# Reworking the opening stage: input tile placement, norm-gain broadcast, engine assignment and the position of the rotary-table build

A Trainium2 kernel in Tile, reviewed for correctness before it was run.

## The reference

~~~python
import jax, jax.numpy as jnp
from jax import lax
import numpy as np
D_MODEL = 1024
BATCH = 1
SEQ = 1024
DEPTH = 1
CHUNK = 64
Q_BLOCK = 128
EPS = 1e-6
MAX_STREAM_OFFSET = 4096
D_RNN = D_MODEL
LRU_BLOCK_W = 256
LRU_BLOCKS = D_RNN // LRU_BLOCK_W
CONV_W = 4
LRU_C = 8.0
MLA_HEADS = 16
V_HEAD = D_MODEL // MLA_HEADS
QK_NOPE = 64
QK_ROPE = 32
QK_HEAD = QK_NOPE + QK_ROPE
Q_LORA = 768
KV_LORA = 256
ROPE_THETA = 10000.0
N_BRANCH = 2
IN_SPLITS = (D_RNN, D_RNN, Q_LORA, KV_LORA, QK_ROPE, N_BRANCH * D_MODEL)
D_IN = sum(IN_SPLITS)
N_GROUPS = 4
EXPERTS_PER_GROUP = 8
N_EXPERTS = N_GROUPS * EXPERTS_PER_GROUP
TOP_K = 2
D_EXPERT = 256
MOE_BLOCK = 128
kernel_name = "hybrid_rglru_mla_hiermoe_block"
def rms_norm(x, g):
    xf = x.astype(jnp.float32)
    y = xf * lax.rsqrt(jnp.mean(xf * xf, axis=-1, keepdims=True) + EPS)
    return (y * g.astype(jnp.float32)).astype(x.dtype)
def causal_conv(x, w, b):
    y = lax.conv_general_dilated(
        x, w[:, None, :].astype(x.dtype), window_strides=(1,),
        padding=[(CONV_W - 1, 0)], dimension_numbers=('NWC', 'WIO', 'NWC'),
        feature_group_count=x.shape[-1])
    return y + b.astype(x.dtype)
def rg_lru(x, wa, ba, wx, bx, lam):
    B, S, _ = x.shape
    xb = x.reshape(B, S, LRU_BLOCKS, LRU_BLOCK_W)
    r = jax.nn.sigmoid((jnp.einsum('bshi,hij->bshj', xb, wa).reshape(B, S, D_RNN) + ba).astype(jnp.float32))
    i = jax.nn.sigmoid((jnp.einsum('bshi,hij->bshj', xb, wx).reshape(B, S, D_RNN) + bx).astype(jnp.float32))
    log_a = -LRU_C * r * jax.nn.softplus(-lam.astype(jnp.float32))
    a = jnp.exp(log_a)
    mult = jnp.sqrt(-jnp.expm1(2.0 * log_a))
    b = mult * (i * x.astype(jnp.float32))
    def combine(left, right):
        a_l, b_l = left
        a_r, b_r = right
        return a_l * a_r, a_r * b_l + b_r
    _, h = lax.associative_scan(combine, (a, b), axis=1)
    return h.astype(x.dtype)
def rope(x, pos):
    half = QK_ROPE // 2
    freq = ROPE_THETA ** (-jnp.arange(half, dtype=jnp.float32) / half)
    ang = pos.astype(jnp.float32)[:, :, None, None] * freq
    cos, sin = jnp.cos(ang), jnp.sin(ang)
    x1 = x[..., :half].astype(jnp.float32)
    x2 = x[..., half:].astype(jnp.float32)
    return jnp.concatenate([x1 * cos - x2 * sin, x1 * sin + x2 * cos], axis=-1).astype(x.dtype)
def chunk_causal_attention(q, k, v):
    B, S, H, _ = q.shape
    scale = QK_HEAD ** -0.5
    outs = []
    for blk in range(S // Q_BLOCK):
        q0 = blk * Q_BLOCK
        k_end = q0 + Q_BLOCK
        qb = q[:, q0:k_end]
        s = jnp.einsum('bqhd,bkhd->bhqk', qb, k[:, :k_end]).astype(jnp.float32) * scale
        q_chunk = (q0 + jnp.arange(Q_BLOCK)) // CHUNK
        k_chunk = jnp.arange(k_end) // CHUNK
        mask = k_chunk[None, :] <= q_chunk[:, None]
        s = jnp.where(mask, s, -jnp.inf)
        p = jax.nn.softmax(s, axis=-1).astype(v.dtype)
        outs.append(jnp.einsum('bhqk,bkhd->bqhd', p, v[:, :k_end]))
    return jnp.concatenate(outs, axis=1).reshape(B, S, H * V_HEAD)
def mla(q_c, kv_c, k_pe, pos, q_a_g, w_uq, kv_a_g, w_ukv, q_norm_g, k_norm_g):
    B, S, _ = q_c.shape
    q = (rms_norm(q_c, q_a_g) @ w_uq).reshape(B, S, MLA_HEADS, QK_HEAD)
    kv = (rms_norm(kv_c, kv_a_g) @ w_ukv).reshape(B, S, MLA_HEADS, QK_NOPE + V_HEAD)
    k_nope, v = kv[..., :QK_NOPE], kv[..., QK_NOPE:]
    k_pe_h = jnp.broadcast_to(k_pe[:, :, None, :], (B, S, MLA_HEADS, QK_ROPE))
    k = jnp.concatenate([k_nope, k_pe_h], axis=-1)
    q = rms_norm(q, q_norm_g)
    k = rms_norm(k, k_norm_g)
    q = jnp.concatenate([q[..., :QK_NOPE], rope(q[..., QK_NOPE:], pos)], axis=-1)
    k = jnp.concatenate([k[..., :QK_NOPE], rope(k[..., QK_NOPE:], pos)], axis=-1)
    return chunk_causal_attention(q, k, v)
def hier_moe(x, wg, bg, we, be, w_gate, w_up, w_down):
    B, S, D = x.shape
    T = B * S
    xt = x.reshape(T, D)
    xf = xt.astype(jnp.float32)
    g_logits = xf @ wg.astype(jnp.float32) + bg.astype(jnp.float32)
    g_prob = jax.nn.softmax(g_logits, axis=-1)
    grp = jnp.argmax(g_logits, axis=-1)
    p_grp = jnp.take_along_axis(g_prob, grp[:, None], axis=1)
    e_logits = (xf @ we.astype(jnp.float32) + be.astype(jnp.float32)).reshape(T, N_GROUPS, EXPERTS_PER_GROUP)
    e_in = jnp.take_along_axis(e_logits, grp[:, None, None], axis=1)[:, 0]
    top_v, top_i = lax.top_k(e_in, TOP_K)
    combine = p_grp * jax.nn.softmax(top_v, axis=-1)
    expert = grp[:, None] * EXPERTS_PER_GROUP + top_i
    A = T * TOP_K
    e_flat = expert.reshape(A)
    tok_flat = jnp.arange(A, dtype=jnp.int32) // TOP_K
    c_flat = combine.reshape(A)
    order = jnp.argsort(e_flat)
    e_sorted = e_flat[order]
    counts = jnp.bincount(e_flat, length=N_EXPERTS)
    padded = (counts + MOE_BLOCK - 1) // MOE_BLOCK * MOE_BLOCK
    starts = jnp.cumsum(counts) - counts
    p_ends = jnp.cumsum(padded)
    p_starts = p_ends - padded
    dest = p_starts[e_sorted] + (jnp.arange(A) - starts[e_sorted])
    P = A + N_EXPERTS * MOE_BLOCK
    n_blk = P // MOE_BLOCK
    tok_pad = jnp.full((P,), T, jnp.int32).at[dest].set(tok_flat[order])
    c_pad = jnp.zeros((P,), jnp.float32).at[dest].set(c_flat[order])
    blk_expert = jnp.clip(jnp.searchsorted(p_ends, jnp.arange(n_blk) * MOE_BLOCK, side='right'), 0, N_EXPERTS - 1)
    x_pad = jnp.concatenate([xt, jnp.zeros((1, D), xt.dtype)], axis=0)[tok_pad].reshape(n_blk, MOE_BLOCK, D)
    def expert_block(args):
        xb, e = args
        hb = jax.nn.silu(xb @ w_gate[e]) * (xb @ w_up[e])
        return hb @ w_down[e]
    y = lax.map(expert_block, (x_pad, blk_expert)).reshape(P, D).astype(jnp.float32) * c_pad[:, None]
    out = jax.ops.segment_sum(y, tok_pad, num_segments=T + 1)[:T]
    return out.astype(x.dtype).reshape(B, S, D)
def setup_inputs(seed: int = 0) -> dict:
    key = jax.random.key(seed)
    ks = jax.random.split(key, 28)
    L = DEPTH
    def nrm(k, shape, s):
        return jax.random.normal(k, shape, jnp.float32) * s
    def gain(k, n):
        return 1.0 + 0.05 * jax.random.normal(k, (L, n), jnp.float32)
    x = jax.random.normal(ks[0], (BATCH, SEQ, D_MODEL), jnp.float32)
    offset = jax.random.randint(ks[1], (BATCH, 1), 0, MAX_STREAM_OFFSET, dtype=jnp.int32)
    positions = offset + jnp.arange(SEQ, dtype=jnp.int32)[None, :]
    a0 = jax.random.uniform(ks[2], (L, D_RNN), jnp.float32, 0.9, 0.999)
    s0 = a0 ** (1.0 / LRU_C)
    lru_lambda = jnp.log(s0) - jnp.log1p(-s0)
    return {
        "x": x,
        "positions": positions,
        "norm_mix_g": gain(ks[3], D_MODEL),
        "w_in": nrm(ks[4], (L, D_MODEL, D_IN), D_MODEL ** -0.5),
        "conv_w": nrm(ks[5], (L, CONV_W, D_RNN), CONV_W ** -0.5),
        "conv_b": nrm(ks[6], (L, D_RNN), 0.02),
        "lru_wa": nrm(ks[7], (L, LRU_BLOCKS, LRU_BLOCK_W, LRU_BLOCK_W), LRU_BLOCK_W ** -0.5),
        "lru_ba": nrm(ks[8], (L, D_RNN), 0.02),
        "lru_wx": nrm(ks[9], (L, LRU_BLOCKS, LRU_BLOCK_W, LRU_BLOCK_W), LRU_BLOCK_W ** -0.5),
        "lru_bx": nrm(ks[10], (L, D_RNN), 0.02),
        "lru_lambda": lru_lambda,
        "q_a_g": gain(ks[11], Q_LORA),
        "w_uq": nrm(ks[12], (L, Q_LORA, MLA_HEADS * QK_HEAD), Q_LORA ** -0.5),
        "kv_a_g": gain(ks[13], KV_LORA),
        "w_ukv": nrm(ks[14], (L, KV_LORA, MLA_HEADS * (QK_NOPE + V_HEAD)), KV_LORA ** -0.5),
        "q_norm_g": gain(ks[15], QK_HEAD),
        "k_norm_g": gain(ks[16], QK_HEAD),
        "w_out": nrm(ks[17], (L, D_MODEL, D_MODEL), D_MODEL ** -0.5),
        "norm_ffn_g": gain(ks[18], D_MODEL),
        "router_group_w": nrm(ks[19], (L, D_MODEL, N_GROUPS), D_MODEL ** -0.5),
        "router_group_b": nrm(ks[20], (L, N_GROUPS), 0.01),
        "router_expert_w": nrm(ks[21], (L, D_MODEL, N_EXPERTS), D_MODEL ** -0.5),
        "router_expert_b": nrm(ks[22], (L, N_EXPERTS), 0.01),
        "w_gate": nrm(ks[23], (L, N_EXPERTS, D_MODEL, D_EXPERT), D_MODEL ** -0.5),
        "w_up": nrm(ks[24], (L, N_EXPERTS, D_MODEL, D_EXPERT), D_MODEL ** -0.5),
        "w_down": nrm(ks[25], (L, N_EXPERTS, D_EXPERT, D_MODEL), D_EXPERT ** -0.5),
    }
def reference(x, positions, norm_mix_g, w_in, conv_w, conv_b, lru_wa, lru_ba, lru_wx, lru_bx,
              lru_lambda, q_a_g, w_uq, kv_a_g, w_ukv, q_norm_g, k_norm_g, w_out, norm_ffn_g,
              router_group_w, router_group_b, router_expert_w, router_expert_b,
              w_gate, w_up, w_down):
    B, S, _ = x.shape
    split_points = np.cumsum(IN_SPLITS)[:-1].tolist()
    h = x
    for l in range(DEPTH):
        u = rms_norm(h, norm_mix_g[l])
        proj = u @ w_in[l]
        x_rnn, g_rnn, q_c, kv_c, k_pe, gate_logits = jnp.split(proj, split_points, axis=-1)
        xa = causal_conv(x_rnn, conv_w[l], conv_b[l])
        ya = rg_lru(xa, lru_wa[l], lru_ba[l], lru_wx[l], lru_bx[l], lru_lambda[l]) * jax.nn.gelu(g_rnn)
        yb = mla(q_c, kv_c, k_pe, positions, q_a_g[l], w_uq[l], kv_a_g[l], w_ukv[l], q_norm_g[l], k_norm_g[l])
        gates = jax.nn.sigmoid(gate_logits.astype(jnp.float32)).reshape(B, S, N_BRANCH, D_MODEL)
        merged = gates[:, :, 0] * ya.astype(jnp.float32) + gates[:, :, 1] * yb.astype(jnp.float32)
        h = h + merged.astype(h.dtype) @ w_out[l]
        h = h + hier_moe(rms_norm(h, norm_ffn_g[l]), router_group_w[l], router_group_b[l],
                         router_expert_w[l], router_expert_b[l], w_gate[l], w_up[l], w_down[l])
    return h
_drawn_inputs = setup_inputs
def setup_inputs(seed=0):
    import zlib
    import numpy as np
    out = dict(_drawn_inputs(seed))
    spreads = {}
    factors = {'lru_ba': 64.0,
     'lru_bx': 59.213,
     'q_a_g': 5.872,
     'kv_a_g': 3.656,
     'q_norm_g': 8.0,
     'k_norm_g': 4.262,
     'router_group_b': 26.309,
     'router_expert_b': 16.453}
    for name, (base, spread) in spreads.items():
        noise = np.random.default_rng([zlib.crc32(name.encode()), seed]).standard_normal(out[name].shape)
        drawn = base * np.exp(spread * noise) if base else spread * noise
        out[name] = __import__('jax').numpy.asarray(drawn.astype(out[name].dtype))
    for name, factor in factors.items():
        out[name] = (out[name] * factor).astype(out[name].dtype)
    return out
~~~

## The kernel before

This version passed the check below.

Parts that the change does not touch are left out, as marked.

~~~python
import math
from collections import deque
from contextlib import ExitStack
import numpy as np
import concourse.bass as bass
from concourse import mybir
from concourse.masks import make_identity
from concourse._compat import with_exitstack
F32 = mybir.dt.float32
F32R = mybir.dt.float32r
BF16 = mybir.dt.bfloat16
I32 = mybir.dt.int32
AF = mybir.ActivationFunctionType
OP = mybir.AluOpType
AX = mybir.AxisListType
PSUM = bass.MemoryType.PSUM
P = 128
T = 1024
D = 1024
NT = T // P
KD = D // P
QL, KVL = 768, 256
H, DN, DR, DV = 16, 64, 32, 64
DQ = DN + DR
NG, EG = 4, 8
NE = NG * EG
DE = 256
EPS = 1e-6
C_X, C_G, C_Q, C_KV, C_PE, C_GA, C_GB = 0, 1024, 2048, 2816, 3072, 3104, 4128
HG = 4
NEG = -1.0e30
OOB = 1 << 20
@with_exitstack
def block_kernel(ctx: ExitStack, tc, a, out):
    nc = tc.nc
    V, S, G, TE = nc.vector, nc.scalar, nc.gpsimd, nc.tensor
    x = a["x"][0]
    w_in = a["w_in"][0]
    def bcast_row(ap1, n):
        return bass.AP(tensor=ap1.tensor, offset=ap1.offset, ap=[[0, P], [1, n]])
    cst = ctx.enter_context(tc.tile_pool(name="cst", bufs=1))
    dram = ctx.enter_context(tc.tile_pool(name="dram", bufs=1, space=bass.MemoryType.DRAM))
    a_d = dram.tile([D, T], F32, name="a_d")
    b_d = dram.tile([D, T], F32, name="b_d")
    q_d = dram.tile([T, H * DQ], F32, name="q_d")
    k_d = dram.tile([H * DN, T], F32, name="k_d")
    pe_d = dram.tile([DR, T], F32, name="pe_d")
    rk_d = dram.tile([H, T], F32, name="rk_d")
    v_d = dram.tile([T, H * DV], F32, name="v_d")
    r_d = dram.tile([H // 2, 4, 512], F32, name="r_d")
    xs = dram.tile([T, D], F32, name="xs")
    table = dram.tile([T * NE, 2], I32, name="table")
    c_d = dram.tile([QL, T], F32, name="c_d")
    h_d = dram.tile([D, T], F32, name="h_d")
    ident = cst.tile([P, P], F32)
    make_identity(nc, ident)
    magic = cst.tile([P, 128], I32)
    G.memset(magic, 0x5F3759DF + 1)
    fold = cst.tile([P, DR], F32)
    ones = cst.tile([P, P], F32)
    G.memset(ones, 1.0)
    def rsqrt(dst, src, shape, pool):
        n = int(np.prod(shape))
        view = lambda t: t if len(shape) == 1 else t.rearrange("p (a b) -> p a b", a=shape[0])
        gi = pool.tile([P, n], I32, tag=f"rsi{n}", name="rs_i")
        tt = pool.tile([P, n], F32, tag=f"rst{n}", name="rs_t")
# ... lines 67 to 69 left out
        if n == 1:
            hs = pool.tile([P, 1], F32, tag="rsh", name="rs_h")
# ... lines 72 to 76 left out
        for it in range(3):
            V.tensor_tensor(t, y, y, op=OP.mult)
            V.scalar_tensor_tensor(t, t, -0.5, src, op0=OP.mult, op1=OP.mult)
            V.scalar_tensor_tensor(dst if it == 2 else y, t, 1.5, y, op0=OP.add, op1=OP.mult)
    def split(hi, lo, src, by=V):
        return S.copy(hi, src), by.tensor_tensor(lo, src, hi.bitcast(F32), op=OP.subtract)
    slots = []
    def add_slots(n, **kw):
        for _ in range(n):
            slots.append(ctx.enter_context(tc.tile_pool(name=f"slot{len(slots)}", bufs=1, reuse_waits="tile", **kw)))
    def new(i, dt=F32):
        return slots[i].tile([P, 1024], dt, tag=f"s{i}", name=f"s{i}")
    add_slots(9)
    up = tc.alloc_tile_pool(name="up", bufs=1, reuse_waits="tile")
    uh = [up.tile([P, KD, 512], F32R, name=f"uh{i}") for i in range(2)]
    ul = [up.tile([P, KD, 512], F32R, name=f"ul{i}") for i in range(2)]
    K4 = KD // 2
    psW = tc.alloc_tile_pool(name="psW", bufs=3, space=PSUM, reuse_waits="tile")
    psA = None
    banks = [0, 4]
    def bank2(nm="ps"):
        banks[0] += 1
        if banks[0] % banks[1] == 0:
            return psW.tile([P, 2, 512], F32, tag="po", name=nm, bufs=1)
        return psW.tile([P, 2, 512], F32, tag="ps", name=nm)
    def bank(nm="ps"):
        return bank2(nm)[:, 0] if psA is None else psA.tile([P, 512], F32, tag="ps", name=nm)
# ... lines 104 to 114 left out
    def unit():
        turn[1] += 1
        return new(3 + turn[1] % 5, F32R)
    begun = {}
    def proj_weights(c0, by=V):
        st = raw_tile().rearrange("p (k f) -> p k f", k=KD)
        nc.sync.dma_start(st, w_in_v[:, :, c0:c0 + P])
        b0 = 3 + 2 * (turn[2] % 3)
        turn[2] += 1
        wh, wl = (new(b0 + n, F32R).rearrange("p (k f) -> p k f", k=KD) for n in range(2))
        split(wh, wl, st, by)
        return wh, wl
    def proj_part(ps, w, hf, sl):
        wh, wl = w
        for n, (l, r) in enumerate(((wh, uh[hf]), (wl, uh[hf]), (wh, ul[hf]))):
            for k in range(KD):
                TE.matmul(ps[:, hf, sl], l[:, k], r[:, k, sl], start=(n == 0 and k == 0), stop=(n == 2 and k == KD - 1))
    def proj_half(ps, w, hf):
        wh, wl = w
        for k in range(KD):
            TE.matmul(ps[:, hf], wh[:, k], uh[hf][:, k], start=(k == 0), stop=False)
            TE.matmul(ps[:, hf], wh[:, k], ul[hf][:, k], start=False, stop=False)
            TE.matmul(ps[:, hf], wl[:, k], uh[hf][:, k], start=False, stop=(k == KD - 1))
    def proj_ft(c0, done):
        if c0 in begun:
            ps, w = begun.pop(c0)
            proj_part(ps, w, 1, slice(256, 512))
        else:
            w = proj_weights(c0)
            ps = bank2()
            proj_half(ps, w, 0)
            proj_half(ps, w, 1)
        done(ps.rearrange("p h t -> p (h t)"))
    ub = {}
    def u_sums(pool):
        for nm in ("t1", "t2", "t3"):
            ub[nm] = tuple(up.tile([P, K4, 512], F32R, name=f"{nm}{q}") for q in "hl")
        for nm, h, k in (("b11", 0, 0), ("b21", 0, K4), ("b22", 1, K4), ("t4", 1, 0)):
            ub[nm] = tuple([t[h][:, k:k + K4] for t in (uh, ul)])
        b12 = ub["t4"]
        f = lambda t, s: t[:, s].bitcast(F32)
        for k in range(0, K4, 2):
            s = slice(k, k + 2)
            tmp = lambda nm: pool.tile([P, 2, 512], F32, tag=nm, name=nm, bufs=1)
            def minus(nm, a, b):
                x, y = tmp(nm), tmp("ty")
                V.tensor_tensor(x, f(a[0], s), f(b[0], s), op=OP.subtract)
                V.tensor_tensor(y, f(a[1], s), f(b[1], s), op=OP.subtract)
                V.tensor_tensor(x, x, y, op=OP.add)
                return x
            def less(nm, a, x):
                y = tmp(nm)
                V.tensor_tensor(y, f(a[0], s), x, op=OP.subtract)
                V.tensor_tensor(y, y, f(a[1], s), op=OP.add)
                return y
            x3 = minus("tx", ub["b22"], b12)
            split(*(t[:, s] for t in ub["t3"]), x3)
            x1 = minus("tz", b12, ub["b11"])
            split(*(t[:, s] for t in ub["t1"]), x1)
            x2 = less("tx", ub["b22"], x1)
            split(*(t[:, s] for t in ub["t2"]), x2)
            x4 = less("tz", ub["b21"], x2)
            split(*(t[:, s] for t in ub["t4"]), x4)
    def pair(c0, o, first, early=False):
        r = []
        for h in range(2):
            r.append(raw_tile().rearrange("p (k f) -> p k f", k=K4))
            nc.sync.dma_start(r[h], w_in_v[:, K4 * h:K4 * h + K4, c0:c0 + 2 * P])
        (a11, a21), (a12, a22) = ((t[:, :, :P], t[:, :, P:]) for t in r)
        s1 = new(8)[:, :512].rearrange("p (k f) -> p k f", k=K4)
        h0, h1_ = slice(0, 512), slice(512, T)
        ps = {}
        def product(a, b, at, go=True):
            w = unit().rearrange("p (q k f) -> p q k f", q=2, k=K4)
            split(w[:, 0], w[:, 1], a)
            if go:
                ps[at] = bank("pw")
            for k in range(K4):
                for n, (l, m) in enumerate(((0, 0), (0, 1), (1, 0))):
                    TE.matmul(ps[at], w[:, l, k], ub[b][m][:, k], start=(go and k == 0 and n == 0),
                              stop=(k == K4 - 1 and n == 2), skip_group_check=True)
        def c11():
            product(a12, "b21", 0, go=False)
            first(o[0][:, h0], ps[0])
        V.tensor_tensor(s1, a21, a22, op=OP.add)
        V.tensor_tensor(a21, a11, a21, op=OP.subtract)
# ... lines 201 to 218 left out
        V.tensor_tensor(o[0][:, h1_], ps[3], o[0][:, h1_], op=OP.add)
    def pair_by(c0, o, func, **kw):
        pair(c0, o, lambda d, ps: S.activation(d, ps, func, **kw))
        S.activation(o[1], o[1], func, **kw)
        S.activation(o[0][:, 512:], o[0][:, 512:], func, **kw)
    rp = tc.alloc_tile_pool(name="rp", bufs=1, side="right", reuse_waits="tile")
    tC = rp.tile([P, 2, NT, DR], F32, name="tC")
    tS = rp.tile([P, 2, NT, DR], F32, name="tS")
    wR = tc.alloc_tile_pool(name="wR", bufs=1, side="right", reuse_waits="tile")
    def rope_tables(w0):
        posi = w0.tile([NT, P], I32, name="posi")
        nc.scalar.dma_start(posi, a["positions"][0].rearrange("(k p) -> k p", p=P))
        posf = w0.tile([NT, P], F32, name="posf")
        V.tensor_copy(posf, posi)
        gqk = w0.tile([P, 2, DQ], F32, name="gqk")
        for i, nm in enumerate(("q_norm_g", "k_norm_g")):
            nc.scalar.dma_start(gqk[:, i, :], bcast_row(a[nm], DQ))
        pp2 = bank("pp2")[:, :NT]
        TE.transpose(pp2, posf, ident[:NT, :NT])
        pos = w0.tile([P, NT], F32, name="pos")
        V.tensor_copy(pos, pp2)
        freq = w0.tile([P, 16], F32, name="freq")
# ... lines 241 to 243 left out
        ang = w0.tile([P, NT, 16], F32, name="ang")
        V.tensor_tensor(ang, pos.unsqueeze(2).to_broadcast([P, NT, 16]),
                        freq.unsqueeze(1).to_broadcast([P, NT, 16]), op=OP.mult)
        ki = w0.tile([P, NT, 16], I32, name="ki")
        V.tensor_scalar(ki, ang, float(1.0 / (2 * math.pi)), None, op0=OP.mult)
        kf = w0.tile([P, NT, 16], F32, name="kf")
# ... lines 250 to 255 left out
        cs = w0.tile([P, 2, NT, 16], F32, name="cs")
        fl = w0.tile([P, NT, 16], F32, name="fl")
        pi = float(np.float32(3.1415925))
        for i in range(2):
            if i == 1:
                V.tensor_scalar(ang, ang, math.pi / 2, None, op0=OP.add)
            for thr, sgn, cmp in ((math.pi, -1.0, OP.is_gt), (-math.pi, 1.0, OP.is_lt)):
                V.tensor_scalar(fl, ang, thr, sgn * 2 * math.pi, op0=cmp, op1=OP.mult)
                V.tensor_tensor(ang, ang, fl, op=OP.add)
            V.tensor_scalar(ang, ang, pi, -pi, op0=OP.min, op1=OP.max)
            S.activation(cs[:, i], ang, AF.Sin)
        for i in range(2):
            g1 = gqk[:, i, DN:DN + 16].unsqueeze(1).to_broadcast([P, NT, 16])
            g2 = gqk[:, i, DN + 16:].unsqueeze(1).to_broadcast([P, NT, 16])
            V.tensor_tensor(tC[:, i, :, :16], cs[:, 1], g1, op=OP.mult)
            V.tensor_tensor(tC[:, i, :, 16:], cs[:, 1], g2, op=OP.mult)
            V.tensor_tensor(tS[:, i, :, 16:], cs[:, 0], g1, op=OP.mult)
            V.scalar_tensor_tensor(tS[:, i, :, :16], cs[:, 0], -1.0, g2, op0=OP.mult, op1=OP.mult)
    with tc.tile_pool(name="wA", bufs=4, side="right", reuse_waits="tile") as wA:
        gmix = wA.tile([P, D], F32, name="gmix", bufs=1)
        xts, rs = {}, {}
        def load_x(i):
            xts[i] = wA.tile([P, D], F32, tag="xt", name="xt")
            nc.sync.dma_start(xts[i], x[i * P:(i + 1) * P, :])
        def prepare(i):
            ss, rs[i] = (wA.tile([P, 1], F32, tag=nm, name=nm) for nm in ("ss", "rs"))
            xns[i] = wA.tile([P, D], F32, tag="xn", name="xn")
            S.activation(xns[i], xts[i], AF.Square, scale=D ** -0.5, accum_out=ss)
            V.tensor_scalar(ss, ss, EPS, None, op0=OP.add)
            rsqrt(rs[i], ss, [1], wA)
        def turn_tile(i, tag):
            xn, r = xns[i], rs[i]
            if i % 2 and i > 3:
                S.activation(xn, xts[i], AF.Copy, scale=r)
                G.tensor_tensor(xn, xn, gmix, op=OP.mult)
            else:
                V.scalar_tensor_tensor(xn, xts[i], r, gmix, op0=OP.mult, op1=OP.mult)
            hh, ii = divmod(i, 4)
            pt = psW.tile([P, 2, 512], F32, tag=tag, name="pt", bufs=1 if tag == "po" else 3)
            pt = pt.rearrange("p h (c t) -> p (h c) t", c=4)
            for k in range(KD):
                TE.transpose(pt[:, k], xn[:, k * P:(k + 1) * P], ident)
            split(uh[hh][:, :, ii * P:(ii + 1) * P], ul[hh][:, :, ii * P:(ii + 1) * P], pt)
        def begin(c0, by):
            begun[c0] = [None, proj_weights(c0, by=by)]
        def start_part(c0, q):
            if begun[c0][0] is None:
                begun[c0][0] = psW.tile([P, 2, 512], F32, tag="ps", name="pp")
            proj_part(*begun[c0], q // 2, slice(256 * (q % 2), 256 * (q % 2) + 256))
        xns = {}
        first = (C_Q, C_Q + P, C_Q + 2 * P)
        load_x(0)
        load_x(1)
        nc.sync.dma_start(gmix, bcast_row(a["norm_mix_g"], D))
        for i in range(2):
            prepare(i)
        begin(first[0], G)
        rope_tables(wR)
        for i in range(2):
            turn_tile(i, "ps")
            load_x(2 + i)
        for i in range(2, 4):
            prepare(i)
        begin(first[1], G)
        begin(first[2], V)
        for i in range(4, NT):
            load_x(i)
        for q in range(3):
            for n, c0 in enumerate(first):
                start_part(c0, q)
                if n < 2:
                    turn_tile(2 * q + 2 + n, "po")
            if q < 2:
                for i in range(2):
                    prepare(2 * q + 4 + i)
    wR.release()
    V.tensor_tensor(fold, ident[:, :DR], ident[:, DR:2 * DR], op=OP.add)
    for g in range(2, 4):
        V.tensor_tensor(fold, fold, ident[:, g * DR:(g + 1) * DR], op=OP.add)
    rows = {}
    prow = cst.tile([P, P], F32)
    G.memset(prow, 0.0)
    r0 = 0
    for nm, n in (("conv_w", 32), ("conv_b", 8), ("lru_ba", 8), ("lru_bx", 8), ("lru_lambda", 8),
                  ("q_a_g", 6), ("kv_a_g", 2), ("norm_ffn_g", 8)):
        src = a[nm][0]
        if nm == "conv_w":
            src = src.rearrange("c (k p) -> (c k) p", p=P)
        else:
            src = src.rearrange("(k p) -> k p", p=P)
        nc.scalar.dma_start(prow[r0:r0 + n, :], src)
        rows[nm] = r0
        r0 += n
    for nm in ("q_norm_g", "k_norm_g"):
# ... lines 350 to 353 left out
    pcol = cst.tile([P, P], F32)
    pp_ = psW.tile([P, 2, 512], F32, tag="po", name="pp", bufs=1)[:, 0, :P]
# ... lines 356 to 359 left out
    sp4 = cst.tile([P, 8], F32)
    nsp4 = cst.tile([P, 8], F32)
    nsp8 = cst.tile([P, 8], F32)
    hba = cst.tile([P, 8], F32)
    hbx = cst.tile([P, 8], F32)
    rq = cst.tile([P, NT], F32)
    rkv = cst.tile([P, NT], F32)
    sspe = cst.tile([P, NT], F32)
    kpeR = cst.tile([P, NT, DR], F32)
    kp = rp.tile([P, NT, DR], F32, name="kp")
    ss4 = rp.tile([P, NT], F32, name="ss4")
    ssq = cst.tile([P, NT, H], F32)
    ssk = cst.tile([P, H, NT], F32)
    halves = cst.tile([P, 62], F32)
    G.memset(halves, 0.0)
    V.tensor_reduce(halves[:, 30:32], ident.rearrange("p (g r) -> p g r", g=2), axis=AX.X, op=OP.add)
    scq = cst.tile([P, NT, H], F32)
    def decay_consts(w0):
        lam = pcol[:, rows["lru_lambda"]:rows["lru_lambda"] + 8]
        ab, z, s1, s2, pl = (w0.tile([P, 8], F32, name=f"dc{i}") for i in range(5))
# ... lines 380 to 397 left out
    def token_sums(sq):
        pss = bank("pss")
        for i in range(NT):
            TE.matmul(pss[:, i:i + 1], sq[:, i * P:(i + 1) * P], ones[:, :1], start=True, stop=True)
        return pss[:, :NT]
    with tc.tile_pool(name="wS", bufs=2, side="right", reuse_waits="tile") as wS:
        sacc = wS.tile([P, T], F32, name="sacc", bufs=1)
        def latent(ft):
            def ev(ps):
                if ft == 0:
                    S.activation(sacc, ps, AF.Square)
                else:
                    sq = wS.tile([P, T], F32, tag="sq", name="sq", bufs=1)
                    S.activation(sq, ps, AF.Square)
                    V.tensor_tensor(sacc, sacc, sq, op=OP.add)
                cq_ = wS.tile([P, T], F32, tag="cq", name="cq")
                S.activation(cq_, ps, AF.Copy, scale=col("q_a_g", ft))
                nc.gpsimd.dma_start(c_d[ft * P:(ft + 1) * P, :], cq_)
            proj_ft(C_Q + P * ft, ev)
# ... lines 417 to 420 left out
        kpT0 = wS.tile([P, T], F32, name="kpT0", bufs=1)
        ps = bank2()
        for hf in range(2):
            for j in range(2):
                for n, r in enumerate((uh, ul)):
                    for g in range(4):
                        TE.matmul(ps[32 * g:32 * g + 32, hf], wpe[:, 2 * g + j], r[hf][:, 2 * g + j].bitcast(F32),
                                  start=(j == 0 and n == 0), stop=(j == 1 and n == 1), tile_position=(0, 32 * g))
        S.copy(kpT0, ps.rearrange("p h t -> p (h t)"))
        u_sums(wS)
        V.tensor_copy(ss4, token_sums(sacc))
        kps = bank("kp").rearrange("p (i d) -> p i d", d=DR)[:, :NT]
        for i in range(NT):
            TE.matmul(kps[:, i], kpT0[:, i * P:(i + 1) * P], fold, start=True, stop=True)
        V.tensor_copy(kp, kps)
    psW.release()
    psA = tc.alloc_tile_pool(name="psS", bufs=8, space=PSUM, reuse_waits="tile")
    with tc.tile_pool(name="wD", bufs=1, side="right", reuse_waits="tile") as wD:
        decay_consts(wD)
        def outs():
            t = wD.tile([P, 2, T + 4], F32, tag="o", name="o", bufs=2)
            return t, [t[:, j, 4:] for j in range(2)]
        ring = lambda nm, dt=F32: wD.tile([P, T], dt, tag="b", name=nm, bufs=6)
        for fp in range(4):
            fs = [2 * fp, 2 * fp + 1]
            c0 = 2 * P * fp
            xr, xo = outs()
            G.memset(xr[:, :, :4], 0.0)
            pair(C_X + c0, xo, S.copy, early=(fp == 0))
            ys, xah, xal = [], [], []
            for j, ft in enumerate(fs):
                y = wD.tile([P, T], F32, tag="y", name="y", bufs=2)
# ... lines 453 to 456 left out
                yh, yl = ring("yh", F32R), ring("yl", F32R)
                split(yh, yl, y)
                ys.append(y)
                xah.append(yh)
                xal.append(yl)
            tb2, tB = outs()
            pair_by(C_GB + c0, tB, AF.Tanh, scale=0.5)
            nc.gpsimd.dma_start(b_d[c0:c0 + 2 * P, :].rearrange("(j p) t -> p j t", p=P), tb2[:, :, 4:])
            lr = raw_tile().rearrange("p (w k f) -> p w k f", w=2, k=2)
            nc.sync.dma_start(lr[:, 0], w_wa[fp].rearrange("(k p) f -> p k f", p=P))
            nc.sync.dma_start(lr[:, 1], w_wx[fp].rearrange("(k p) f -> p k f", p=P))
            lw = [unit().rearrange("p (q k f) -> p q k f", q=2, k=2) for _ in range(2)]
            for w in range(2):
                split(lw[w][:, 0], lw[w][:, 1], lr[:, w])
            ths, pls = [], []
            for j, ft in enumerate(fs):
                for w in range(2):
                    ps = [bank("psl") for _ in range(2)]
                    for hf in range(2):
                        for jj in range(2):
                            for n, (l, r) in enumerate(((0, xah), (0, xal), (1, xah))):
                                TE.matmul(ps[hf], lw[w][:, l, jj, j * P:(j + 1) * P], r[jj][:, hf * 512:(hf + 1) * 512],
                                          start=(jj == 0 and n == 0), stop=(jj == 1 and n == 2))
                    pls.append(ps)
            for j, ft in enumerate(fs):
                ths.append([])
                for w, hb in ((0, hba), (1, hbx)):
                    t = ring("thr" if w == 0 else "thi")
                    for hf in range(2):
                        S.activation(t[:, hf * 512:(hf + 1) * 512], pls[2 * j + w][hf], AF.Tanh, bias=hb[:, ft:ft + 1],
                                     scale=0.5)
                    ths[j].append(t)
            _, tA = outs()
            pair_by(C_GA + c0, tA, AF.Tanh, scale=0.5)
            for j, ft in enumerate(fs):
                av, a2, y, th = ring("av"), ring("a2"), ys[j], ths[j]
                S.activation(av, th[0], AF.Exp, bias=nsp4[:, ft:ft + 1], scale=nsp4[:, ft:ft + 1])
                S.activation(a2, th[0], AF.Exp, bias=nsp8[:, ft:ft + 1], scale=nsp8[:, ft:ft + 1])
                S.activation(th[0], th[0], AF.Tanh, bias=sp4[:, ft:ft + 1], scale=sp4[:, ft:ft + 1])
                V.scalar_tensor_tensor(a2, a2, 1.0, th[0], op0=OP.add, op1=OP.mult)
                V.scalar_tensor_tensor(y, th[1], 1.0, y, op0=OP.add, op1=OP.mult)
                S.activation(a2, a2, AF.Sqrt, scale=0.25)
                V.tensor_tensor(y, a2, y, op=OP.mult)
                V.tensor_tensor_scan(th[1], av, y, initial=0.0, op0=OP.mult, op1=OP.add)
# ... lines 501 to 503 left out
    with tc.tile_pool(name="wG", bufs=2, side="right", reuse_waits="tile") as wG:
        for fp in range(4):
            gg, hg = (wG.tile([P, 2, T], F32, tag=nm, name=nm) for nm in ("gg", "hg"))
# ... lines 507 to 511 left out
    lk = tc.alloc_tile_pool(name="lk", bufs=1, side="right", reuse_waits="tile")
    ckh = lk.tile([P, 2, T], F32R, name="ckh")
    ckl = lk.tile([P, 2, T], F32R, name="ckl")
    with tc.tile_pool(name="wB", bufs=2, side="right", reuse_waits="tile") as wB:
        def latents(c0):
            t = wB.tile([P, 2, T], F32, tag="o", name="o")
            o = [t[:, j] for j in range(2)]
            pair(c0, o, S.copy)
            sacc, sq = (wB.tile([P, T], F32, tag=nm, name=nm, bufs=1) for nm in ("sacc", "sq"))
            S.activation(sacc, o[0], AF.Square)
# ... lines 522 to 524 left out
        def inverse(dst, pss, n):
            sr = wB.tile([P, NT], F32, tag="sr", name="sr")
# ... lines 527 to 529 left out
        for j in range(2):
            g1 = col("kv_a_g", j)
            S.activation(ckh[:, j], o[j], AF.Copy, scale=g1)
            V.scalar_tensor_tensor(ckl[:, j], o[j], g1, ckh[:, j].bitcast(F32), op0=OP.mult, op1=OP.subtract)
        ksq = wB.tile([P, NT, DR], F32, name="ksq", bufs=1)
        S.activation(ksq, kp, AF.Square)
        V.tensor_reduce(sspe, ksq, axis=AX.X, op=OP.add)
        t1 = wB.tile([P, NT, DR], F32, name="t1", bufs=1)
# ... lines 538 to 543 left out
        rec = wB.tile([P, NT], F32, name="rec", bufs=1)
        V.reciprocal(rec, rkv)
        V.tensor_tensor(kpeR, kpeR, rec.unsqueeze(2).to_broadcast([P, NT, DR]), op=OP.mult)
        for j in range(2):
            S.activation(oq[j], oq[j], AF.Copy, scale=col("q_a_g", 4 + j))
            nc.gpsimd.dma_start(c_d[(4 + j) * P:(5 + j) * P, :], oq[j])
        kpT = wB.tile([P, T], F32, tag="sq", name="kpT", bufs=1)
        for hf in range(2):
            pt = bank("ptk").rearrange("p (c t) -> p c t", c=4)
            for i in range(4):
                TE.transpose(pt[:DR, i], kpeR[:, 4 * hf + i], ident)
            V.tensor_copy(kpT[:DR, hf * 512:(hf + 1) * 512].rearrange("p (i t) -> p i t", i=4), pt[:DR])
        nc.gpsimd.dma_start(pe_d, kpT[:DR])
        V.tensor_tensor(ss4, ss4, token_sums(sq_), op=OP.add)
        inverse(rq, ss4, QL)
    up.release()
    psA.release()
    psA = None
    psW = tc.alloc_tile_pool(name="psW1", bufs=3, space=PSUM, reuse_waits="tile")
# ... lines 563 to 565 left out
    lp = tc.alloc_tile_pool(name="lp", bufs=1, side="right", reuse_waits="tile")
    cqh = lp.tile([P, 6, T], F32R, name="cqh")
    cql = lp.tile([P, 6, T], F32R, name="cql")
# ... lines 569 to 578 left out
    def side_bank(nm):
        return psW.tile([P, 2, 512], F32, tag="po", name=nm, bufs=1)
    def load_ukv(g):
# ... lines 582 to 586 left out
        for t in range(2):
            split(*(o[:, t].rearrange("p k (h d) -> p (k h) d", h=4) for o in (wh, wl)), st[:, :, t])
        return wh, wl
    def load_uq(g):
        wq = []
        for k2 in range(3):
# ... lines 593 to 595 left out
            wh, wl = (new(b0 + n, F32R)[:, :768].rearrange("p (k f) -> p k f", k=2) for n in range(2))
            split(wh, wl, st)
            wq.append((wh, wl))
        return wq
    def keys(pp, wC):
# ... lines 601 to 603 left out
        for hf in range(2):
            for k in range(2):
                for n, (l, r) in enumerate(((wh, ckh), (wh, ckl), (wl, ckh))):
                    TE.matmul(ps[:, hf], l[:, 0, k, c], r[:, k, hf * 512:(hf + 1) * 512],
                              start=(k == 0 and n == 0), stop=(k == 1 and n == 2))
        ps = ps.rearrange("p h t -> p (h t)")
        kt = wC.tile([P, T], F32, tag="kt", name="kt")
        sq = new(17 + pp)
        S.activation(sq, ps, AF.Square)
        S.activation(kt, ps, AF.Copy, scale=col("k_norm_g", 0))
        nc.gpsimd.dma_start(k_d[pp * P:(pp + 1) * P, :], kt)
        sqs.append(sq)
# ... lines 616 to 631 left out
    def keys_scale(sst):
        pt = side_bank("pts").rearrange("p h (c t) -> p (h c) t", c=4)
        for i in range(NT):
            TE.transpose(pt[:, i], sst[:, i * P:(i + 1) * P], ident)
        pt = pt.rearrange("p i (g m) -> p i g m", g=4)
        for s in range(2):
            V.tensor_copy(ssk[:, 8 * s:8 * s + 8].rearrange("p (g j) i -> p i g j", g=4), pt[:, :, :, 2 * s:2 * s + 2])
        bk = lambda t: t.unsqueeze(1).to_broadcast([P, H, NT])
        V.tensor_tensor(ssk, ssk, bk(rkv), op=OP.mult)
# ... lines 641 to 646 left out
    def spread(flat):
        pt = side_bank("ptr")[:, 0, :P]
        TE.transpose(pt, flat, ident)
        V.tensor_copy(prow, pt)
        nc.gpsimd.dma_start(rk_d.rearrange("h (i t) -> (h i) t", t=P), prow)
    def values(g, hb, wC):
        wh, wl = ukv[g]
        vt = wC.tile([P, 4, 4, DV], F32, tag="vt", name="vt")
        ps = bank2("pv").rearrange("p b (t f) -> p (b t) f", t=2)
        for t in range(4):
            i = hb * 4 + t
            for k in range(2):
                for n, (l, r) in enumerate(((ckh, wh), (ckh, wl), (ckl, wh))):
                    TE.matmul(ps[:, t], l[:, k, i * P:(i + 1) * P], r[:, 1, k], start=(k == 0 and n == 0),
                              stop=(k == 1 and n == 2))
        for t in range(4):
            i = hb * 4 + t
# ... lines 664 to 669 left out
    def queries(g, hb, wC):
        gs = slice(g * 4, g * 4 + 4)
        wq = uq[g]
        qt = wC.tile([P, 4, 4, DQ], F32, tag="qt", name="qt")
        i4 = slice(hb * 4, hb * 4 + 4)
        for t in range(4):
# ... lines 676 to 678 left out
            for k in range(6):
                for n, (l, r) in enumerate(((cqh, 0), (cqh, 1), (cql, 0))):
                    TE.matmul(p2[:, t % 2, :384], l[:, k, i * P:(i + 1) * P], wq[k // 2][r][:, k % 2],
                              start=(k == 0 and n == 0), stop=(k == 5 and n == 2))
            run_late()
            for _ in range(min(2 if g == 3 else 1, len(extra))):
# ... lines 685 to 690 left out
            jk = wC.tile([P, 2, 4, DQ], F32, tag="jk", name="jk")
            for q in range(2):
                S.activation(jk[:, q], p4[:, q], AF.Square, scale=rq[:, i - 1 + q:i + q])
            V.tensor_reduce(ssq[:, i2, gs], jk, axis=AX.X, op=OP.add)
            t1 = wC.tile([P, 2, 4, DR], F32, tag="t1", name="t1")
# ... lines 696 to 706 left out
    NP = H // 2
    SETS = ((17, 18, 19, 20, 21, 22, 23, 24), (3, 4, 5, 6, 7, 8, 11, 12))
    LD = ((9, 10), (25, 26))
    VA, ACC, PT = (27, 28), ((37, 38), (31, 32)), (33, 34, 35, 36, 29, 30)
    YR, AD, BD, RB, RR = 13, 14, 15, 16, 0
    wo = {}
    def load_wo(c):
        s8, res = SETS[c], []
        for k2 in range(4):
# ... lines 716 to 718 left out
            wh, wl = (new(s8[2 * k2 + n], F32R).rearrange("p (k f) -> p k f", k=2) for n in range(2))
            split(wh, wl, st)
            res.append((wh, wl))
        wo[c] = res
# ... lines 723 to 744 left out
    gq = cst.tile([DQ, 1], F32, name="gq")
    V.memset(gq, 1.0)
    V.tensor_copy(gq[:DN], col("q_norm_g", 0)[:DN])
    mx = cst.tile([P, 2, R2], F32, name="mx")
    mx2 = cst.tile([P, 2, NT], F32, name="mx2")
# ... lines 750 to 772 left out
    def turn_head(pp, j, w):
        src = loaded.pop((pp, j, w))
        hi, lo = sets[pp % 2][j][2 * w:2 * w + 2]
        if w == 1:
            split(hi[:DQ], lo[:DQ], src[:DQ])
            return
        side = side_bank("ptq") if psA is None and j >= 0 else None
        for b, pt in enumerate(banks_of(2, "ptq") if side is None else [side[:, b] for b in range(2)]):
            half = slice(b * 512, (b + 1) * 512)
            for i in range(4):
                TE.transpose(pt[:DQ, i * P:(i + 1) * P], src[:, 4 * b + i], ident)
            S.activation(hi[:DQ, half], pt[:DQ], AF.Copy, scale=gq)
            V.scalar_tensor_tensor(lo[:DQ, half], pt[:DQ], gq, hi[:DQ, half].bitcast(F32),
                                   op0=OP.mult, op1=OP.subtract)
    def peak(pp, i, js):
# ... lines 788 to 790 left out
        for j in js:
# ... lines 792 to 797 left out
            for b, ps in enumerate(pss):
                TE.matmul(ps[:, :cn], qh[:R1, i * P:(i + 1) * P], kh[:R1, b * cn:(b + 1) * cn], start=True, stop=True)
                V.tensor_reduce((mx[:, j, R1 + i:R1 + i + 1], mx2[:, j, i:i + 1])[b], ps[:, :cn], axis=AX.X, op=OP.max, negate=True)
    def set_peak(pp):
        V.tensor_tensor(mx[:, :, R1 + 4:], mx[:, :, R1 + 4:], mx2[:, :, 4:], op=OP.min)
        pt = bank("ptm").rearrange("p (j t) -> p j t", j=4)
        for j in range(2):
            TE.transpose(pt[:R2, j, :P], mx[:, j], ident)
        for j in range(2):
            V.tensor_tensor(sets[pp % 2][j][0][R0:R2].rearrange("p (c t) -> p c t", c=NT),
                            pt[R0:R2, j, :P].unsqueeze(1).to_broadcast([R2 - R0, NT, P]),
                            cq[R0:R2].rearrange("p (c t) -> p c t", c=NT), op=OP.mult)
    pts = [0]
# ... lines 811 to 830 left out
    def attend(pp, c, pTs):
        va = loaded[pp].rearrange("p (i j d) -> p i j d", i=NT, j=2)
        if c == 0:
            po[pp] = [psA.tile([P, 512], F32, tag=f"po{s}", name="po", bufs=1) for s in range(2)]
# ... lines 835 to 916 left out
    with tc.tile_pool(name="wC", bufs=2, side="right", reuse_waits="tile") as wC:
# ... lines 918 to 926 left out
    with tc.tile_pool(name="wC", bufs=2, side="right", reuse_waits="tile") as wC:
# ... lines 928 to 954 left out
    psA = tc.alloc_tile_pool(name="psA", bufs=6, space=PSUM, reuse_waits="tile")
# ... lines 956 to 984 left out
    GF, XN, XT = 13, (14, 15), 16
    hp = tc.alloc_tile_pool(name="hp", bufs=1, reuse_waits="tile")
    idx = hp.tile([P, NE, 2], I32, name="idx")
    nblk = hp.tile([P, NE + 1], I32, name="nblk")
    vals = hp.tile([P, NT, 2, 2], F32, name="vals")
    rank8 = hp.tile([P, NT, 2], F32, name="rank8")
    gi8 = hp.tile([P, NT], F32, name="gi8")
    ei8 = hp.tile([P, NT, 2], F32, name="ei8")
    wE1 = tc.alloc_tile_pool(name="wE1", bufs=1, reuse_waits="tile")
    wE = tc.alloc_tile_pool(name="wE", bufs=2, reuse_waits="tile")
    wr = wE1.tile([P, KD, NG + NE], F32, name="wr")
    rb = wE1.tile([P, NG + NE], F32, name="rb")
    io = wE1.tile([P, EG], F32, name="io")
    io128 = wE1.tile([P, P], F32, name="io128")
    striu = wE1.tile([P, P], F32R, name="striu")
    allr = wE1.tile([P, P], F32R, name="allr")
# ... lines 1001 to 1045 left out
    HL, HD = (17, 18, 19, 20, 21, 22, 23, 24), (3, 4, 5, 6)
    YT, XTM = [], ((35, 36), (37, 38))
    order = [g * EG + j for j in range(EG) for g in range(NG)]
    ws = {}
    def load_part(n, e, q, by=nc.sync):
        src = a[("w_gate", "w_up", "w_down")[q // 2]][0]
        src = src[e] if isinstance(e, int) else src[bass.ds(e, 1)].rearrange("o a b -> (o a) b")
# ... lines 1053 to 1060 left out
    todo = [(n - q // 4, q) for n in range(NE + 1) for q in range(6) if 0 <= n - q // 4 < NE]
    def load_parts(count, by=nc.sync):
        for _ in range(min(count, len(todo))):
            n, q = todo.pop(0)
            load_part(n, order[n], q, by)
    due = {0: 3, 1: 3, 2: 2, 8: 5, 9: 1, 10: 2, 11: 2, 12: 2, 13: 2, 14: 2, 15: 2, 16: 5}
    hi_turn, last_split, hl = [0], [], {}
    def weights(w6, by=V):
        parts = []
        for q in range(4):
# ... lines 1071 to 1077 left out
    ss8 = wE1.tile([P, NT, 2], F32, name="ss8")
    rs8 = wE1.tile([P, NT], F32, name="rs8")
    lg8 = wE1.tile([P, NT, NG + NE], F32, name="lg8")
    acum = [None]
    def small(nm, sh, bufs=2, dt=F32):
        return wE.tile([P] + sh, dt, tag=nm, name=nm, bufs=bufs)
# ... lines 1084 to 1091 left out
    def norm(i):
        h = h1[i]
        ms = wE.tile([P, 1], F32, tag="ms", name="ms")
# ... lines 1095 to 1123 left out
    def route(i, before=None):
        if not pz:
            pz.append(psW.tile([P, 2, 512], F32, tag="po", name="pr", bufs=1))
# ... lines 1127 to 1139 left out
        A = small("A", [2, NG, EG])
# ... lines 1141 to 1143 left out
        A = A.rearrange("p q g e -> p q (g e)")
# ... lines 1145 to 1148 left out
        if acum[0] is not None:
            TE.matmul(pr, allr, acum[0], start=False, stop=True)
            nacc = wE.tile([P, NE], F32R, tag="acum", name="acum", bufs=3)
# ... lines 1152 to 1188 left out
    psW = tc.alloc_tile_pool(name="psW2", bufs=3, space=PSUM, reuse_waits="tile")
# ... lines 1190 to 1196 left out
    for n in range(2, len(units) + 1):
        def turned():
            if n == 2:
                logits(*q0)
# ... lines 1201 to 1227 left out
    with tc.tile_pool(name="wM", bufs=2, reuse_waits="tile") as wM:
# ... lines 1229 to 1241 left out
        def gate_up(xp, hl, mid=None):
# ... lines 1243 to 1253 left out
            hb = wM.tile([P, DE], F32, tag="hb", name="hb", bufs=1)
            gated[:] = [S.activation(hb, pg[:, 0], AF.Silu).ins, V.tensor_tensor(hb, hb, pg[:, 1], op=OP.mult).ins]
            return pp, hb, between
        def turn_h(pp, hb):
# ... lines 1258 to 1261 left out
            hh, hl_ = (wM.tile([P, 2, P], F32R, tag=f"hT{q}", name="hT", bufs=1) for q in range(2))
# ... lines 1263 to 1274 left out
        def down(n, hT, wd, ix, grp=None):
# ... lines 1276 to 1279 left out
            else:
                pw = psW.tile([P, 2, 512], F32, tag="po", name="py", bufs=1)
# ... lines 1282 to 1344 left out
        with tc.If(nmax > 1):
# ... lines 1346 to 1349 left out
            ent = wM.tile([P, NT, 2, 2], I32, name="ent", bufs=1)
# ... lines 1351 to 1354 left out
            place = wM.tile([P, NT, 2], I32, name="place", bufs=1)
# ... lines 1356 to 1360 left out
            with tc.For_i(0, NE) as ev:
                nb = nc.values_load(nblk[0:1, bass.ds(ev, 1)], min_val=0, max_val=T // P)
                with tc.For_i(1, nb) as bv:
                    i2 = wM.tile([P, 2], I32, tag="i2", name="i2")
# ... lines 1365 to 1373 left out
_INS = ["x", "positions", "norm_mix_g", "w_in", "conv_w", "conv_b", "lru_wa", "lru_ba", "lru_wx", "lru_bx",
        "lru_lambda", "q_a_g", "w_uq", "kv_a_g", "w_ukv", "q_norm_g", "k_norm_g", "w_out", "norm_ffn_g",
        "router_group_w", "router_group_b", "router_expert_w", "router_expert_b", "w_gate", "w_up", "w_down"]
def kernel(**inputs):
# ... lines 1378 to 1382 left out
    for name in _INS:
        v = np.ascontiguousarray(inputs[name])
        arrays[f"in_{name}_dram"] = v
        args[name] = nc.dram_tensor(f"in_{name}_dram", v.shape, mybir.dt.from_np(v.dtype), kind="ExternalInput").ap()
    out = nc.dram_tensor("out_0_dram", (1, T, D), F32, kind="ExternalOutput").ap()
# ... lines 1388 to 1392 left out
~~~

## The change

The opening stage normalises and transposes eight token tiles while the first three latent projections start. The change puts the x tiles, two per buffer, into space that the later operand sums will occupy. It broadcasts the norm gain with a K=1 ones matmul instead of a 128-row DMA, and it moves the gain multiply and weight splits from GpSimd to the Vector engine. The rotary tables now come after the last transposed tile, and `issue_after` keeps them and the second pair of squares from delaying the critical chain.

~~~diff
--- before.py
+++ after.py
@@ -147,9 +147,9 @@
         done(ps.rearrange("p h t -> p (h t)"))
     ub = {}
     def u_sums(pool):
         for nm in ("t1", "t2", "t3"):
-            ub[nm] = tuple(up.tile([P, K4, 512], F32R, name=f"{nm}{q}") for q in "hl")
+            ub[nm] = tuple(up.tile([P, K4, 512], F32R, tag=f"{nm}{q}", name=f"{nm}{q}") for q in "hl")
         for nm, h, k in (("b11", 0, 0), ("b21", 0, K4), ("b22", 1, K4), ("t4", 1, 0)):
             ub[nm] = tuple([t[h][:, k:k + K4] for t in (uh, ul)])
         b12 = ub["t4"]
         f = lambda t, s: t[:, s].bitcast(F32)
@@ -271,12 +271,14 @@
             V.tensor_tensor(tC[:, i, :, 16:], cs[:, 1], g2, op=OP.mult)
             V.tensor_tensor(tS[:, i, :, 16:], cs[:, 0], g1, op=OP.mult)
             V.scalar_tensor_tensor(tS[:, i, :, :16], cs[:, 0], -1.0, g2, op0=OP.mult, op1=OP.mult)
     with tc.tile_pool(name="wA", bufs=4, side="right", reuse_waits="tile") as wA:
-        gmix = wA.tile([P, D], F32, name="gmix", bufs=1)
+        gmix, grow = (wA.tile([P, D], F32, name=nm, bufs=1) for nm in ("gmix", "grow"))
         xts, rs = {}, {}
         def load_x(i):
-            xts[i] = wA.tile([P, D], F32, tag="xt", name="xt")
+            if i % 2 == 0:
+                t = up.tile([P, 2, D], F32, tag=("t1h", "t1l", "t2h", "t2l")[i // 2], name="xt")
+                xts[i], xts[i + 1] = t[:, 0], t[:, 1]
             nc.sync.dma_start(xts[i], x[i * P:(i + 1) * P, :])
         def prepare(i):
             ss, rs[i] = (wA.tile([P, 1], F32, tag=nm, name=nm) for nm in ("ss", "rs"))
             xns[i] = wA.tile([P, D], F32, tag="xn", name="xn")
@@ -284,41 +286,44 @@
             V.tensor_scalar(ss, ss, EPS, None, op0=OP.add)
             rsqrt(rs[i], ss, [1], wA)
         def turn_tile(i, tag):
             xn, r = xns[i], rs[i]
-            if i % 2 and i > 3:
-                S.activation(xn, xts[i], AF.Copy, scale=r)
-                G.tensor_tensor(xn, xn, gmix, op=OP.mult)
-            else:
-                V.scalar_tensor_tensor(xn, xts[i], r, gmix, op0=OP.mult, op1=OP.mult)
+            V.scalar_tensor_tensor(xn, xts[i], r, gmix, op0=OP.mult, op1=OP.mult)
             hh, ii = divmod(i, 4)
             pt = psW.tile([P, 2, 512], F32, tag=tag, name="pt", bufs=1 if tag == "po" else 3)
             pt = pt.rearrange("p h (c t) -> p (h c) t", c=4)
             for k in range(KD):
                 TE.transpose(pt[:, k], xn[:, k * P:(k + 1) * P], ident)
-            split(uh[hh][:, :, ii * P:(ii + 1) * P], ul[hh][:, :, ii * P:(ii + 1) * P], pt)
-        def begin(c0, by):
-            begun[c0] = [None, proj_weights(c0, by=by)]
+            turned[:] = split(uh[hh][:, :, ii * P:(ii + 1) * P], ul[hh][:, :, ii * P:(ii + 1) * P], pt)
+        def begin(c0):
+            begun[c0] = [None, proj_weights(c0)]
         def start_part(c0, q):
             if begun[c0][0] is None:
                 begun[c0][0] = psW.tile([P, 2, 512], F32, tag="ps", name="pp")
             proj_part(*begun[c0], q // 2, slice(256 * (q % 2), 256 * (q % 2) + 256))
         xns = {}
         first = (C_Q, C_Q + P, C_Q + 2 * P)
+        turned = []
         load_x(0)
+        nc.sync.dma_start(grow[:1], a["norm_mix_g"])
         load_x(1)
-        nc.sync.dma_start(gmix, bcast_row(a["norm_mix_g"], D))
+        pg = psW.tile([P, 2, 512], F32, tag="po", name="pg", bufs=1)
+        for hf in range(2):
+            TE.matmul(pg[:, hf], ones[:1], grow[:1, hf * 512:(hf + 1) * 512], start=True, stop=True)
+        V.tensor_copy(gmix, pg.rearrange("p h t -> p (h t)"))
         for i in range(2):
             prepare(i)
-        begin(first[0], G)
-        rope_tables(wR)
+        begin(first[0])
         for i in range(2):
             turn_tile(i, "ps")
             load_x(2 + i)
-        for i in range(2, 4):
-            prepare(i)
-        begin(first[1], G)
-        begin(first[2], V)
+            if i == 0:
+                cast0 = turned[0]
+        with tc.issue_after(cast0.ins):
+            for i in range(2, 4):
+                prepare(i)
+        begin(first[1])
+        begin(first[2])
         for i in range(4, NT):
             load_x(i)
         for q in range(3):
             for n, c0 in enumerate(first):
@@ -327,8 +332,10 @@
                     turn_tile(2 * q + 2 + n, "po")
             if q < 2:
                 for i in range(2):
                     prepare(2 * q + 4 + i)
+        with tc.issue_after(turned[1].ins):
+            rope_tables(wR)
     wR.release()
     V.tensor_tensor(fold, ident[:, :DR], ident[:, DR:2 * DR], op=OP.add)
     for g in range(2, 4):
         V.tensor_tensor(fold, fold, ident[:, g * DR:(g + 1) * DR], op=OP.add)
~~~

## The check

The check is the build for the chip, then a run in the instruction-level simulator with its race detector on. The run must end, and the outputs must be finite and agree with the reference within bounds. The ways it can end:

A. it passes
B. a data race: two accesses to the same memory (SBUF, PSUM or DRAM) that nothing orders, a PSUM bank conflict among them
C. a semaphore race: a wait that different increments can meet, or an increment or clear that is not ordered with a wait and can change what the wait sees
D. deadlock or hang: instructions wait on each other for ever, whether the build finds the cycle, the simulator stops, or the run times out
E. NaN or inf turns up in an output or on the way
F. wrong values: finite, but they differ from the reference by more than the check allows
G. a read of memory that was never written or still holds another tile's data, or an access out of bounds
H. the build refuses the kernel: no space, an operand or instruction that the hardware rules do not allow, or a check of the builder such as low-precision accumulation
I. the chip stops the program with an error

## The review, before the run

**PSUM slots around the moved `rope_tables` (least trust).**
- psW has three "ps" slots and one "po" slot, two banks each, so all eight banks are used.
- "ps" tiles are first written in this order: pt0, pt1, the three `pp` tiles of `begun`, then `pp2`, because `bank("pp2")` takes banks[0]=1 and so "ps".
- Before the change `pp2` came first. Now all three slots hold open projections when it asks for one. They are freed only by `proj_ft`, which is traced later.
- `pp2` therefore waits for `latent(0)`: the last quarter of `proj_part`, then `S.activation(sacc, ps, AF.Square)` and the `cq_` copy. None of these takes data from the rotary tables. `col("q_a_g", ft)` comes from `prow`/`pcol` through "po", which is free after tile 7.
- A cycle is possible only through SBUF. `sacc` and `cq_` live in wS, which reuses the space of wA and wR, and most wR tiles cannot be released until `pp2` runs.
- wR is about 5 KiB on the right side, beside `rp`. wS is 32 KiB: sacc 4, cq 8, sq 4, kpT0 4, tx/ty/tz 12.
- With tags at rising offsets in a pool that ends at the same edge, wR lies under tz and ty, while sacc and cq lie over wA. `reuse_waits="tile"` then makes only the late sums wait, and one released `pp` lets `pp2` through.
- If a right-side pool placed its first tag at the edge, sacc would lie on wR, and the build would report a deadlock. The shown code does not settle the layout.

**x tiles in `up`.**
- `[P, 2, D]` and `[P, K4, 512]` are both 8 KiB, and the tags now match explicitly.
- Even i allocates and odd i uses the second half. The load order 0,1,2,3,4..7 respects this, and i//2 gives four distinct tags.
- No x tile reuses a slot. `u_sums` writes t1/t2 only after both readers (Square and the scaled multiply) are finished, and Tile orders that. The two DMAs write disjoint halves.

**Gain broadcast.**
- `a["norm_mix_g"]` is (1, 1024) and `grow[:1]` is [1, 1024].
- The matmul reads only partition 0 of `ones` and `grow`, so the unwritten rows of `grow` are never touched.
- Each output is 512 fp32, one bank, with start and stop set. Both halves are written before the Vector copy.
- `pg` is the first "po" tile and is released by that copy before `turn_tile(2)`. Multiplying by 1.0 over K=1 adds no meaningful error.
- `gmix` and `grow` get separate tags from their names, as `dc{i}` does.

**`issue_after`.**
- `turned[:] = split(...)` holds the ScalarE copy and the Vector subtract.
- `cast0` is tile 0's copy. It needs xn0, gmix and transposes, and nothing from `prepare(2)` or `prepare(3)`.
- `turned[1]` is tile 7's subtract and needs nothing from the rotary tables. Neither edge closes a cycle.
- The later `def turned()` rebinds the name after the last `turn_tile`, so it does no harm.

**Rotating tiles.** xn, ss and rs have four buffers. At most tiles i to i+3 are live, because 4 and 5 are prepared after 2 and 3 are turned.

**Space.** wA loses 16 KiB of xt and gains 4 KiB of grow. `up` already contained the six sum tiles, so its total is unchanged.

**Projection parts.** q=0,1,2 read token tiles 0-1, 2-3 and 4-5, each turned earlier in the code. The fourth quarter stays in `proj_ft`. Each part finishes its accumulation group before the next start in the same bank, as before.

**Numerics and engines.**
- Odd tiles now use the same fused Vector multiply as even tiles.
- GpSimd reads no PSUM.
- The split writes F32R operands as before.

**Chances:** A 66%, B 2%, C 1%, D 22%, E 1%, F 3%, G 2%, H 3%, I 0%.

Forecast: A

## The result

The version deadlocked.

~~~text
DeadlockException: Deadlock detected!
Tile s2_1175 (needed by I-1176, InstDMACopy from kernel.py::182) is waiting for a slot of tag 's2' (without tag= or offset=, a tile's tag is its name) of pool 'slot2' (bufs=1); all of that tag's slots are held by s2_871.
Tile s0_1177 (needed by I-1178, InstDMACopy from kernel.py::182) is waiting for a slot of tag 's0' (without tag= or offset=, a tile's tag is its name) of pool 'slot0' (bufs=1); all of that tag's slots are held by s0_1030.
Tile pp2_625 (needed by I-626, InstMatmult from kernel.py::237) is waiting for a slot of tag 'ps' of pool 'psW' (bufs=3); all of that tag's slots are held by pp_259, pp_296, pp_333.
Tile s4_1037 (needed by I-1038, InstTensorCopy from kernel.py::82) is waiting for a slot of tag 's4' (without tag= or offset=, a tile's tag is its name) of pool 'slot4' (bufs=1); all of that tag's slots are held by s4_813.
Tile s1_1304 (needed by I-1305, InstDMACopy from kernel.py::473) is waiting for a slot of tag 's1' (without tag= or offset=, a tile's tag is its name) of pool 'slot1' (bufs=1); all of that tag's slots are held by s1_1032.
If the tiles on a line above must be live at the same time, raise bufs= for their tag or give some of them another tag.
  line 1395, in kernel: with _tile.TileContext(nc) as tc:
~~~

## The repair

A later version passed the same check. Against the failing version:

~~~diff
--- before.py
+++ after.py
@@ -227,19 +227,19 @@
     wR = tc.alloc_tile_pool(name="wR", bufs=1, side="right", reuse_waits="tile")
     def rope_tables(w0):
         posi = w0.tile([NT, P], I32, name="posi")
         nc.scalar.dma_start(posi, a["positions"][0].rearrange("(k p) -> k p", p=P))
         posf = w0.tile([NT, P], F32, name="posf")
         V.tensor_copy(posf, posi)
         gqk = w0.tile([P, 2, DQ], F32, name="gqk")
         for i, nm in enumerate(("q_norm_g", "k_norm_g")):
             nc.scalar.dma_start(gqk[:, i, :], bcast_row(a[nm], DQ))
-        pp2 = bank("pp2")[:, :NT]
+        pp2 = psW.tile([P, 2, 512], F32, tag="po", name="pp2", bufs=1)[:, 0, :NT]
         TE.transpose(pp2, posf, ident[:NT, :NT])
         pos = w0.tile([P, NT], F32, name="pos")
         V.tensor_copy(pos, pp2)
         freq = w0.tile([P, 16], F32, name="freq")
         fr = np.float32(10000.0) ** (-np.arange(16, dtype=np.float32) / np.float32(16))
         for j in range(16):
             G.memset(freq[:, j:j + 1], float(np.float32(fr[j])))
         ang = w0.tile([P, NT, 16], F32, name="ang")
         V.tensor_tensor(ang, pos.unsqueeze(2).to_broadcast([P, NT, 16]),
@@ -294,21 +294,20 @@
             for k in range(KD):
                 TE.transpose(pt[:, k], xn[:, k * P:(k + 1) * P], ident)
             turned[:] = split(uh[hh][:, :, ii * P:(ii + 1) * P], ul[hh][:, :, ii * P:(ii + 1) * P], pt)
         def begin(c0):
             begun[c0] = [None, proj_weights(c0)]
         def start_part(c0, q):
             if begun[c0][0] is None:
                 begun[c0][0] = psW.tile([P, 2, 512], F32, tag="ps", name="pp")
             proj_part(*begun[c0], q // 2, slice(256 * (q % 2), 256 * (q % 2) + 256))
-        xns = {}
+        xns, turned = {}, []
         first = (C_Q, C_Q + P, C_Q + 2 * P)
-        turned = []
         load_x(0)
         nc.sync.dma_start(grow[:1], a["norm_mix_g"])
         load_x(1)
         pg = psW.tile([P, 2, 512], F32, tag="po", name="pg", bufs=1)
         for hf in range(2):
             TE.matmul(pg[:, hf], ones[:1], grow[:1, hf * 512:(hf + 1) * 512], start=True, stop=True)
         V.tensor_copy(gmix, pg.rearrange("p h t -> p (h t)"))
         for i in range(2):
             prepare(i)
~~~

## Which parts matter

Each of these was run through the same check:

- only the part of the repair at lines 236 to 236 (from `pp2 = bank("pp2")[:, :NT]`) of the failing version: passed the check
- only the part of the repair at lines 303 to 305 (from `xns = {}`) of the failing version: deadlocked, as before

## Why

**The fault.** The change moves `rope_tables(wR)` from before `turn_tile(0)` to after the loop over `q`, and the line `pp2 = bank("pp2")[:, :NT]` inside it stays. With `psA` still `None`, `bank` calls `bank2`. `begin` and `turn_tile` do not go through the counter. Unless a left-out line calls it earlier, this call makes `banks[0]` 1, and 1 % 4 is not 0, so `pp2` is a "ps" tile of `psW`, which has three slots.

**Code order.** Before the change the "ps" tiles came as pp2, pt0, pt1, pp, pp, pp, and short readers freed the first three. After it they come as pt0, pt1, pp, pp, pp, pp2. The holders pp_259, pp_296 and pp_333 are first written by `start_part` at q = 0. The waiter pp2_625 comes after them. The holders' last accesses come later still, in `latent` through `proj_ft`: the fourth `proj_part`, then the `AF.Square` activation (into `sacc` for the first holder, into `sq` for the other two) and the `cq_` copy. So pp2 asks for a slot that only code after it can free.

**Closing the cycle.** That alone need not deadlock, because ready work may be reordered. The message names waiters as late as I-1305, so the scheduler did look far past pp2. One released `pp` would have been enough, yet all three are held. Hence not even pp_259, the first of the three, reached the end of its readers.

- Those readers take no data from the rotary tables in any line shown.
- They do write `sacc` and `cq_` in pool wS. That pool is allocated on the right after wA and wR are released, and so reuses their space.
- The wR tiles from `pos` onward, as far as shown, are read only after the pp2 transpose, and all of them but `freq`, which is filled by memsets, are also written only after it.
- If `sacc` or `cq` lies over one of those wR tiles, then pp waits for the wS tile, the wS tile for wR, wR for pp2, and pp2 for pp.

No other path back was found in the shown code. The message prints no line for `sacc`, `cq` or wR, so this link is inferred.

The other four lines of the message fit as consequences. They concern `slot` buffers wanted by later loads and splits, two of them the DMA in `pair`. The later `psS` pool takes all eight banks, six of which the three pp tiles of psW still hold.

**The repair.** `pp2 = psW.tile([P, 2, 512], F32, tag="po", name="pp2", bufs=1)[:, 0, :NT]` puts pp2 in the single "po" slot. Its predecessor there is the `pt` of tile 7, freed by the `split` in `turn_tile`, which stands earlier and depends on nothing later. The copy to `pos` then frees pp2 for the next "po" tile, `pp_`. pp2 no longer depends on any pp, so the cycle is cut: a cure, not a silenced check.

The line also takes one call off the bank counter, so some later `bank2` calls fall on other tags. The passing run shows that this does no harm here.

The runs of parts decide. Line 236 alone passed. The edit to `xns` and `turned` alone deadlocked as before; it only merges two initialisations.

**Not settled.** The evidence does not show which wS tile lies over wR, or whether a left-out line (those filling `pcol`, for example) adds another path from pp2 to the readers of pp. Keeping "ps" with a fourth slot would not fit, since three "ps" and one "po" slot of two banks each already fill PSUM. Moving the call back before the three `pp` tiles is not run in this version.

## On a chip

The build raised this when the TileContext closed, so no program reached a chip. The cycle is in the kernel's own buffer reuse, not a whim of the checker: waits built from it could never be met, and the Trainium skill page "Debugging Trainium Hangs" lists an unsatisfiable set of dependencies as a cause of kernel hangs.

## The review in hindsight

The review found the waiter, the holders and even a closing link, then forecast A with 22% on D. It wrote that `pp2` waits for `latent(0)` and that "If a right-side pool placed its first tag at the edge, sacc would lie on wR, and the build would report a deadlock."

The step that went wrong, as far as the evidence shows, is "With tags at rising offsets in a pool that ends at the same edge, wR lies under tz and ty, while sacc and cq lie over wA." From it came "one released `pp` lets `pp2` through". The layout was assumed, and the review itself said that the shown code does not settle it. The message shows all three `pp` tiles held, which contradicts that layout's outcome.

What the code did show before any run: `rope_tables` sits between the allocation of three long-lived "ps" tiles and their release, with three slots in the tag. Also, wS follows wR on the same side with `reuse_waits="tile"`. An ordering that is safe only under an unproved address layout should have moved the forecast to D. The remark "None of these takes data from the rotary tables" covered data but left reuse of space to that guess.

The checks of the x tiles, the gain broadcast and `issue_after` met no contradiction: the version with only line 236 changed keeps all of them and passed.

## What to carry to other kernels

When a block of code is moved, list again the first writes of each tag it uses, in the new order, and find which line frees the slot it will need. If that line stands after the block, look for any path from the block back to it, reuse of a released pool's space included, not only data. A short-lived tile belongs in a tag whose previous holder is freed by earlier code. Here one line that changed the tag was enough.
